# A change to a kernel

A Trainium2 kernel in raw Bass. Each change is traced through the code before it is run; then its result is given, and at the end why.

## The inputs

From the reference program:

~~~python
D_MODEL = 1024
BATCH = 1
SEQ = 256
DEPTH = 1
DEC_BATCH = 1
DEC_SEQ = 1024
PAST_LEN = 256
GRID_W = 64
N_HEADS = 8
HEAD_DIM = 64
V_DIM = 2 * HEAD_DIM
ATTN_WIDTH = N_HEADS * V_DIM
D_HYENA = D_MODEL // 2
HYENA_ORDER = 2
FILTER_EMB = 33
FILTER_HIDDEN = 64
D_FF = 4 * D_MODEL
ROPE_THETA = 10000.0
EPS = 1e-6
Q_BLOCK = 128
DECAY_TARGET = 1e-2
FAST_DECAY_PCT = 0.3
SLOW_DECAY_PCT = 1.5
Q_COLS = N_HEADS * 2 * HEAD_DIM
K_COLS = N_HEADS * 2 * HEAD_DIM
V_COLS = N_HEADS * V_DIM
HY_COLS = 3 * D_HYENA
GATE_COLS = 2 * D_MODEL
IN_COLS = Q_COLS + K_COLS + V_COLS + HY_COLS + GATE_COLS
SPLITS = (Q_COLS, Q_COLS + K_COLS, Q_COLS + K_COLS + V_COLS, Q_COLS + K_COLS + V_COLS + HY_COLS)
kernel_name = "diff_hyena_prefix_dit_step"
~~~

The reference program's inputs, by name, type and shape:

~~~text
x_prompt: float32 [1, 256, 1024]
x_sample: float32 [1, 1024, 1024]
cache_k: float32 [1, 1, 256, 8, 2, 64]
cache_v: float32 [1, 1, 256, 8, 128]
c: float32 [1, 1024]
c_ctx: float32 [1024]
w_ada: float32 [1, 1024, 6144]
b_ada: float32 [1, 6144]
norm1_g: float32 [1, 1024]
norm2_g: float32 [1, 1024]
w_in: float32 [1, 1024, 6656]
lam_q1: float32 [1, 64]
lam_k1: float32 [1, 64]
lam_q2: float32 [1, 64]
lam_k2: float32 [1, 64]
attn_subln_g: float32 [1, 128]
conv_w: float32 [1, 3, 1536]
conv_b: float32 [1, 1536]
filt_w1: float32 [1, 33, 64]
filt_b1: float32 [1, 64]
filt_w2: float32 [1, 64, 64]
filt_b2: float32 [1, 64]
filt_w3: float32 [1, 64, 2048]
filt_freq: float32 [1, 64]
hy_bias: float32 [1, 2, 512]
w_br_attn: float32 [1, 1024, 1024]
w_br_hy: float32 [1, 512, 1024]
w_out: float32 [1, 1024, 1024]
w_up: float32 [1, 1024, 4096]
w_down: float32 [1, 4096, 1024]
final_g: float32 [1024]
~~~

## The kernel

This version passes the check below. Parts that the changes do not touch are left out, as marked.

~~~python
from contextlib import ExitStack, contextmanager
import math
import numpy as np
import concourse.bass as bass
from concourse import mybir
F32 = mybir.dt.float32
F32R = mybir.dt.float32r
ALU = mybir.AluOpType
ACT = mybir.ActivationFunctionType
AX = mybir.AxisListType
P = 128
D = 1024
KD = D // P
CTX, LAT, PAST = 256, 1024, 256
T = CTX + LAT
TT = T // P
SEGS = [(0, CTX), (CTX, LAT)]
CHUNKS = [(0, 256), (256, 512), (768, 512)]
NC = len(CHUNKS)
BANKS = 2 * NC
# ... lines 21 to 33 left out
class Room:
# ... lines 35 to 42 left out
    def over(self, name, offset, shape, dt=F32):
        return self.nc.alloc_sbuf_tensor_at(f"{self.name}_{name}", shape, dt, offset=offset)
    def sem(self, name):
        self.sems.append(self.nc.alloc_semaphore(name=f"{self.name}_{name}"))
        return self.sems[-1]
# ... lines 48 to 59 left out
def products(pe, out, w_hi, w_lo, x_hi, x_lo, first, last, loose=False):
    pe.matmul(out, w_hi, x_hi, start=first, stop=False, skip_group_check=loose)
    pe.matmul(out, w_hi, x_lo, start=False, stop=False, skip_group_check=loose)
    return pe.matmul(out, w_lo, x_hi, start=False, stop=last, skip_group_check=loose)
def tiles(c):
    at, m = CHUNKS[c]
# ... lines 66 to 69 left out
CTX_Q, LAT_Q = CTX // P, LAT // P
UNITS = CTX_Q + LAT_Q
KEYS = CTX + PAST + LAT
KEY_LAT = CTX + PAST
# ... lines 74 to 80 stand in the diff
    LOAD_LATE = {0: 2, 5: 1, 6: 2, 7: 1, 8: 1, 10: 2, 11: 1, 12: 1, 15: 1, 16: 1, 17: 1}
    assert sum(ADA_AT) + sum(ADA_LATE.values()) == WITH_ADA == sum(ADA_AT) + sum(LOAD_LATE.values())
    V_ORDER = [(n, t) for n in range(NB) for group in value_groups(n) for t in group]
    QK_O = N_QK * NC
    AHEAD = 2
    with stage(nc, "hd") as st:
        st.clears = True
        first_at = st.place()
        raw = [st.sb(f"raw{s}", [P, KD, P]) for s in range(2)]
        assert st.place() == ahead_at[0]
        st.sb("ahead0", [P, 2 * KD * P])
        assert st.place() == ahead_at[1]
# ... lines 93 to 95 left out
        w_hi, w_lo = (ahead + [later[f"w{x}{s}"] for s in (2, 3)] for x, ahead in (("hi", ahead_hi), ("lo", ahead_lo)))
# ... lines 97 to 107 left out
        next_at = first_weights_at(first_at)
        size = 4 * KD * P
        assert qk_at <= next_at and next_at + 6 * size <= free_to
        next_raw = [st.over(f"nextraw{j}", next_at + j * size, [P, KD, P]) for j in range(2)]
# ... lines 112 to 117 stand in the diff
        (hi_done, lo_done, out_mm, quarter, evac, tables_in, cache_in, new_k_out, prep, rotated, part_h, part_l,
         part_out, cond_in, sigm, silu, ada_dot, fin) = (st.sem(n) for n in (
            "hi_done", "lo_done", "out_mm", "quarter", "evac", "tables_in", "cache_in", "new_k_out", "prep", "rotated",
            "part_h", "part_l", "part_out", "cond_in", "sigm", "silu", "ada_dot", "fin"))
# ... lines 122 to 129 left out
        def _(sp):
# ... lines 131 to 153 left out
            for n in range(N_QK):
# ... lines 155 to 159 left out
                sp.wait_ge(evac, (n + 1) * NC)
# ... lines 161 to 197 left out
        def _(act):
            def weights(j):
                act.wait_ge(raw_in[j % 2], 16 * ((j - AHEAD) // 2 + 1))
                if QUARTERS <= j < N_QK + QUARTERS:
                    act.wait_ge(out_mm, NC * (j - QUARTERS + 1))
# ... lines 203 to 206 left out
                act.activation(w_hi[j % QUARTERS][:], raw[j % 2][:], ACT.Copy).then_inc(hi_done, 1)
# ... lines 208 to 217 left out
            for n in range(N_QK):
# ... lines 219 to 224 left out
                for c, (at, m) in enumerate(CHUNKS):
                    to = at + PAST if n % 2 and c else at
                    act.wait_ge(out_mm, n * NC + c + 1)
                    act.activation(qk[n % 2][:, to:to + m], bank[(n * NC + c) % 8][:, 0:m], ACT.Copy
# ... lines 229 to 238 left out
        def _(pool):
            def weights(j):
                pool.wait_ge(hi_done, j + 1 - AHEAD)
                pool.tensor_tensor(w_lo[j % QUARTERS][:], raw[j % 2][:], w_hi[j % QUARTERS][:], ALU.subtract
                                   ).then_inc(lo_done, 1)
            def rotate(n):
# ... lines 245 to 252 left out
                pool.tensor_tensor(qk[s][:, at], qk[s][:, at], swp[s][:], ALU.add).then_inc(rotated, 1)
# ... lines 254 to 267 left out
        def _(pe):
            for n in range(N_QK):
                s = n % QUARTERS
                if n >= AHEAD:
                    pe.wait_ge(lo_done, n + 1 - AHEAD)
                for c, (at, m) in enumerate(CHUNKS):
                    o = n * NC + c
# ... lines 275 to 280 stand in the diff
            wv_hi, wv_lo = ([w[s][:].rearrange("p (k x) c -> p k (x c)", k=2) for s in range(QUARTERS)]
                            for w in (w_hi, w_lo))
            o = QK_O
            for n in range(NB):
                for group in value_groups(n):
                    pe.wait_ge(evac, o + len(group) - 8)
                    for kq in range(QUARTERS):
                        if group[0] == 0:
                            pe.wait_ge(lo_done, N_QK + n * QUARTERS + kq + 1 - AHEAD)
                        for x, t in enumerate(group):
                            tok = slice(t * P, (t + 1) * P)
                            for kk in range(2):
                                k = 2 * kq + kk
                                mm = products(pe, bank[(o + x) % 8][:], h_hi[:, k, tok], h_lo[:, k, tok],
# ... lines 295 to 301 left out
        def _(dve):
            def lower(n):
                dve.wait_ge(part_h, n + 1)
                dve.tensor_tensor(part_lo[:, 0:width(n)], qk[n % 2][:], part_hi[:, 0:width(n)], ALU.subtract
                                  ).then_inc(part_l, 1)
            def modulation(n):
                dve.wait_ge(wa_in[n % 2], 16 * (n // 2 + 1))
                for seg in range(2):
                    if n or seg:
                        dve.wait_ge(ada_dot, 2 * n + seg)
# ... lines 312 to 317 stand in the diff
            for n in range(N_QK):
                if n >= 2:
                    lower(n - 2)
                for x in range(sum(ADA_AT[:n]), sum(ADA_AT[:n + 1])):
                    modulation(x)
            for n in (N_QK - 2, N_QK - 1):
                lower(n)
# ... lines 325 to 333 left out
            for s in range(2):
                m = dve.tensor_tensor(g.mod[:, FIRST_ADA:ADA_U, s], mod2[:, :, s], g.bada[:, FIRST_ADA:ADA_U],
                                      ALU.add)
# ... lines 337 to 354 left out
def stage_attention(nc, g, h_hi, h_lo, w_hi, w_lo, l0_all, ss_all):
    N = U_U + G_U
    OUTS = N * NC
    FIRST_OUTS = NC
# ... lines 359 to 367 left out
    for part, to in enumerate((slice(CTX, CTX + FOURTH), slice(CTX + 2 * FOURTH - 1, CTX + FOURTH - 1, -1),
                               slice(CTX + 3 * FOURTH, CTX + 4 * FOURTH),
                               slice(CTX + 3 * FOURTH - 1, CTX + 2 * FOURTH - 1, -1))):
# ... lines 371 to 373 left out
    with stage(nc, "at") as st:
# ... lines 375 to 382 left out
        st.sb("first", [P, 4 * KD * P])
# ... lines 384 to 396 left out
        raw_in, qk_in, v_in, gate_out, o_stored, qk, maxed, exped = ([st.sem(f"{n}{s}") for s in range(2)] for n in (
            "raw_in", "qk_in", "v_in", "gate_out", "o_stored", "qk", "maxed", "exped"))
        (hi_done, lo_done, out_mm, evac, cw_in, cleared, middle, left, convolved, conv_out, small, combined, turned,
         moved, pv, o_out, o_squared, hy_v_in) = (st.sem(n) for n in (
# ... lines 401 to 409 left out
        def _(sp):
# ... lines 411 to 425 left out
            for u in range(STEPS):
# ... lines 427 to 430 left out
                if n is not None and n >= U_U:
                    sp.wait_ge(evac, NC * (n + 1))
# ... lines 433 to 456 left out
        def _(pool):
# ... lines 458 to 464 left out
            def weights(j):
                pool.wait_ge(hi_done, j + 1 - AHEAD)
                pool.tensor_tensor(w_lo[j % 2][:], raw[j % 2][:], w_hi[j % 2][:], ALU.subtract).then_inc(lo_done, 1)
# ... lines 468 to 477 left out
        def _(pe):
            def projection():
                for n in range(N):
                    if n >= AHEAD:
                        pe.wait_ge(lo_done, n + 1 - AHEAD)
                    for c, (at, m) in enumerate(THIRDS):
                        if n or c:
                            pe.wait_ge(evac, n * NC + c)
# ... lines 486 to 551 left out
        def _(act):
            def weights(j):
                act.wait_ge(raw_in[j % 2], 16 * ((j - AHEAD) // 2 + 1))
                if j >= 2:
                    act.wait_ge(out_mm, NC * (j - 1))
                act.activation(w_hi[j % 2][:], raw[j % 2][:], ACT.Copy).then_inc(hi_done, 1)
# ... lines 558 to 572 left out
            def weigh_middle(n):
# ... lines 574 to 577 left out
                act.wait_ge(evac, NC * (n + 1))
# ... lines 579 to 625 left out
        def _(dve):
# ... lines 627 to 633 left out
            def combine(u):
# ... lines 635 to 644 left out
                dve.scalar_tensor_tensor(out=a[:, 0:nk], in0=e[1][:, 0:nk], scalar=coef[:], in1=e[0][:, 0:nk],
                                         op0=ALU.mult, op1=ALU.add).then_inc(combined, 1)
            def weigh_left(n):
                dve.wait_ge(middle, n + 1)
                for col, to, m in PIECES[n]:
                    ins = dve.scalar_tensor_tensor(out=conv[:, to], in0=pad[n % 2][:, col - 1:col - 1 + m],
                                                   scalar=cw[:, n, 0:1], in1=conv[:, to], op0=ALU.mult, op1=ALU.add)
                ins.then_inc(left, 1)
            def weigh_right(n):
                dve.wait_ge(left, n + 1)
                for col, to, m in PIECES[n]:
                    ins = dve.scalar_tensor_tensor(out=conv[:, to], in0=pad[n % 2][:, col + 1:col + 1 + m],
                                                   scalar=cw[:, n, 2:3], in1=conv[:, to], op0=ALU.mult, op1=ALU.add)
# ... lines 658 to 684 left out
LAT_FT, CTX_FT = LAT // P, CTX // P
FTILES = LAT_FT + CTX_FT
HALF_T = [LAT // 2 // P, CTX // 2 // P]
# ... lines 688 to 707 left out
    return (ctx + [(LAT_FT, 2)] + [(j, c) for j in odd for c in range(2)] + [(1, 2)]
            + [(j, c) for j in even for c in range(2)])
def filter_runs():
    out = []
# ... lines 712 to 717 stand in the diff
ADA_N = 256
ADA_K = 4
ADA_BLOCKS = FIRST_ADA * P // ADA_N
# ... lines 721 to 723 left out
def stage_head(nc, g, h_hi, h_lo, h_at):
# ... lines 725 to 744 left out
    with stage(nc, "fd") as st:
# ... lines 746 to 755 left out
        at = h_at
# ... lines 757 to 771 left out
        assert at + 2 * HT * half <= h_at + 2 * KD * row
        x_row = [st.over(f"xrow{k}", h_at + (KD + k) * row, [P, T]) for k in range(KD)]
# ... lines 774 to 777 left out
        at = x_at + 4 * NL * CH
# ... lines 779 to 791 left out
        mod_bank = st.bank("mod")
# ... lines 793 to 796 left out
        (net_in, cond_in, w3_in, late_in, decay_c, decay_l, cleared, made_const, sig, done, lam_mm, lam_e, fb_done, net_mm,
         net_pre, net_y, net_h, w3_sum, w3_h, w3_l, f_h, f_l) = (st.sem(x) for x in (
            "net_in", "cond_in", "w3_in", "late_in", "decay_c", "decay_l", "cleared", "made_const", "sig", "done", "lam_mm",
            "lam_e", "fb_done", "net_mm", "net_pre", "net_y", "net_h", "w3_sum", "w3_h", "w3_l", "f_h", "f_l"))
        (taps, mixed, made, split_hi, spec_mm, scaled, crossed, step_done, ada_mm, ada_row, ada_turn, mod_done, a_done,
         nothing) = (st.sem(x) for x in (
            "taps", "mixed", "made", "split_hi", "spec_mm", "scaled", "crossed", "step_done", "ada_mm", "ada_row",
            "ada_turn", "mod_done", "a_done", "nothing"))
        (squared, token_sums, var_done, std_done, rstd_done, spread, r_done, xa_done, shifted, h_h, h_l) = (
            st.sem(x) for x in ("squared", "token_sums", "var_done", "std_done", "rstd_done", "spread", "r_done", "xa_done",
                                "shifted", "h_h", "h_l"))
        low0 = [st.sem(f"low0_{p}") for p in range(PAIRS)]
        low1_ctx, low1_odd, low1_even = (st.sem(f"low1_{n}") for n in ("ctx", "odd", "even"))
        stream_in = [st.sem(f"stream_in{s}") for s in range(STREAM)]
        ada_in = [st.sem(f"ada_in{s}") for s in range(2)]
        row_in = [st.sem(f"row_in{k}") for k in range(KD)]
        tab_in = [st.sem(f"tab_in{s}") for s in range(TAB_SLOTS)]
        stored = [st.sem(f"stored{s}") for s in range(OB)]
        w_in, w_split, w_low = st.sem("w_in"), st.sem("w_split"), st.sem("w_low")
        bias_in = st.sem("bias_in")
        slot = H * half
        w_raw = [st.over(f"wraw{j}", x_at + (NL + H) * half + 4 * KD * P * j, [P, KD, P]) for j in range(2)]
        w_at = [x_at + slot, x_at + 2 * slot]
        w_hi, w_lo = ([st.over(f"w{x}{j}", w_at[j] + i * 4 * KD * P, [P, KD, P], F32R) for j in range(2)]
# ... lines 821 to 830 left out
        def home(o, p):
            return eo[PAIR_HOME[PAIR_ORDER.index((o, p))]]
# ... lines 833 to 856 left out
        def unit_end(m):
            return m // M * R + RUN_AT[m % M + 1]
# ... lines 859 to 896 left out
        def _(sp):
# ... lines 898 to 954 left out
            for u in range(CTX_UNITS, M):
# ... lines 956 to 960 left out
                if u >= ROWS_FROM and u != ODD_UNITS:
                    sp.wait_ge(made, len(PAIR_ORDER))
                    k = 2 * (u - ROWS_FROM - (u > ODD_UNITS))
                    for k in range(k, min(k + 2, KD)):
                        sp.dma_start(x_row[k][:], g.d["xT"][k]).then_inc(row_in[k], 16)
# ... lines 966 to 974 left out
        def _(pool):
            def load_table(m):
                used = slice(0, len(operands(m % M)))
# ... lines 978 to 985 stand in the diff
                pool.wait_ge(split_hi, i + 1)
                pool.tensor_tensor(lo_of(x), src, hi_of(x), ALU.subtract).then_inc(low, 1)
            def first_lows(p):
                for i in range(FIRST_AT[p], FIRST_AT[p + 1]):
                    lower(i, low0[p])
# ... lines 991 to 1002 left out
            for u in range(CTX_UNITS, M):
                next_table(u)
                if u == CTX_UNITS + 1:
                    for i in range(CTX_AT, ODD_AT):
                        lower(i, low1_ctx)
                if ODD_UNITS <= u < ODD_UNITS + 4:
                    at = ODD_AT + 2 * (u - ODD_UNITS)
                    for i in range(at, at + 2):
                        lower(i, low1_odd)
            for u in range(M):
                next_table(M + u)
                for i in range(EVEN_AT + 2 * u, min(EVEN_AT + 2 * u + 2, len(SPLITS))):
                    lower(i, low1_even)
                if u >= ODD_UNITS and u - ODD_UNITS < len(POOL_LOWS):
                    k = POOL_LOWS[u - ODD_UNITS]
                    pool.wait_ge(h_h, k + 1)
                    pool.tensor_tensor(h_lo[:, k], x_row[k][:], h_hi[:, k], ALU.subtract).then_inc(h_l, 1)
            for j in range(2):
                pool.wait_ge(w_split, j + 1)
                pool.tensor_tensor(w_lo[j][:], w_raw[j][:], w_hi[j][:], ALU.subtract).then_inc(w_low, 1)
# ... lines 1023 to 1025 left out
        def _(pe):
# ... lines 1027 to 1077 left out
            def unit(m):
# ... lines 1079 to 1092 left out
                for i, part in enumerate(parts):
# ... lines 1094 to 1098 left out
                    mm.then_inc(spec_mm, 1)
# ... lines 1100 to 1167 left out
        def _(act):
# ... lines 1169 to 1189 left out
            def first_split(p):
                act.wait_ge(made, PAIR_ORDER.index((0, p)) + 1)
# ... lines 1192 to 1196 left out
            def scale(x):
                act.wait_ge(spec_mm, x + 1)
# ... lines 1199 to 1204 left out
            def odd_split(p):
                act.wait_ge(made, PAIR_ORDER.index((1, p)) + 1)
# ... lines 1207 to 1209 left out
            def shift(k):
# ... lines 1211 to 1219 left out
                act.wait_ge(shifted, POOL_LOWS.index(k) + 1)
                act.activation(h_hi[:, k], dst[:], ACT.Copy).then_inc(h_h, 1)
# ... lines 1222 to 1275 left out
            act.wait_ge(made, PAIR_ORDER.index((1, 0)) + 1)
# ... lines 1277 to 1283 left out
            act.wait_ge(spec_mm, ODD_DONE)
# ... lines 1285 to 1296 left out
            act.wait_ge(spec_mm, R)
# ... lines 1298 to 1301 left out
            for u in range(CTX_UNITS, M):
# ... lines 1303 to 1309 left out
                if u == M - 3:
                    act.wait_ge(w_in, 32)
                    for j in range(2):
                        act.activation(w_hi[j][:], w_raw[j][:], ACT.Copy).then_inc(w_split, 1)
        @block.vector
        def _(dve):
# ... lines 1316 to 1325 left out
            def sine_argument(n, i):
# ... lines 1327 to 1329 left out
                step(dve.tensor_scalar(n_[:, cols], y[:, cols], 1 / (2 * math.pi), ROUND, ALU.mult, ALU.add))
                step(dve.tensor_scalar(n_[:, cols], n_[:, cols], -ROUND, None, ALU.add))
                step(dve.scalar_tensor_tensor(out=y[:, cols], in0=n_[:, cols], scalar=-TWO_PI_HI, in1=y[:, cols],
                                              op0=ALU.mult, op1=ALU.add))
                step(dve.scalar_tensor_tensor(out=y[:, cols], in0=n_[:, cols], scalar=-TWO_PI_LO, in1=y[:, cols],
                                              op0=ALU.mult, op1=ALU.add))
                dve.tensor_scalar(y[:, cols], y[:, cols], PI_F, -PI_F, ALU.min, ALU.max).then_inc(net_y, 1)
            def w3_sums(o):
                dve.tensor_tensor(w3[0:HID, o], w3_raw[0:HID, 0, o], w3_raw[0:HID, 1, o], ALU.add)
# ... lines 1339 to 1343 left out
            def pair(s):
# ... lines 1345 to 1359 left out
                if lat:
# ... lines 1361 to 1368 left out
                    for i in range(2):
                        dve.tensor_tensor(out[:, 2 * i], t[:, 2 * i], t[:, 2 * i + 1], ALU.add)
# ... lines 1371 to 1383 left out
            def modulations():
                for s in range(2):
                    ins = dve.tensor_tensor(g.mod[:, 0:FIRST_ADA, s], pm[:, :, s], g.bada[:, 0:FIRST_ADA], ALU.add)
# ... lines 1387 to 1389 left out
                for s in range(2):
                    ins = dve.scalar_tensor_tensor(out=a[:, :, s], in0=g.mod[:, KD:2 * KD, s], scalar=1.0, in1=g.n1[:],
                                                   op0=ALU.add, op1=ALU.mult)
                ins.then_inc(a_done, 1)
            def cross(m):
# ... lines 1395 to 1397 left out
                dve.wait_ge(spec_mm, x + 1)
# ... lines 1399 to 1402 left out
                dve.scalar_tensor_tensor(out=ob[x % OB][:], in0=bank_of(x)[:], scalar=wf[:, w:w + 1], in1=high[:],
                                         op0=ALU.mult, op1=ALU.add)
                w, op = (w, ALU.subtract) if c == 0 else (FTILES + w, ALU.add)
                dve.scalar_tensor_tensor(out=high[:], in0=bank_of(x)[:], scalar=wf[:, w:w + 1], in1=high[:],
                                         op0=ALU.mult, op1=op).then_inc(crossed, 1)
            def multiply(k):
                dve.wait_ge(row_in[k], 16)
                for s, (at, m) in enumerate(SEGS):
                    x = x_row[k][:, at:at + m]
                    ins = dve.scalar_tensor_tensor(out=x, in0=x, scalar=a[:, k, s:s + 1], in1=acc[:, at:at + m],
                                                   op0=ALU.mult, op1=ALU.mult)
# ... lines 1414 to 1420 stand in the diff
                ins.then_inc(h_l, 1)
            dve.wait_ge(net_in, 64)
            dve.tensor_scalar(fb[:], vec[:, 0:2], vec[:, 2:3], None, ALU.mult).then_inc(fb_done, 1)
            dve.wait_ge(sig, 1)
# ... lines 1425 to 1429 left out
            const(dve.tensor_reduce(lam_s[:], lam_p[:], AX.X, ALU.add))
# ... lines 1431 to 1436 left out
            const(dve.scalar_tensor_tensor(out=g.neg_lam[:], in0=lam_x[:, 1:2], scalar=-LAM_INIT, in1=lam_x[:, 0:1],
                                           op0=ALU.add, op1=ALU.subtract))
# ... lines 1439 to 1457 left out
            dve.tensor_scalar(r[:], p_sum, 1.0 / D, EPS, ALU.mult, ALU.add).then_inc(var_done, 1)
# ... lines 1459 to 1482 left out
            cross(M + ODD_UNITS + 1)
            lower(0)
            cross(M + ODD_UNITS + 2)
# ... lines 1486 to 1493 stand in the diff
    if tile < HALF_T[0]:
        at = CTX + mirror * (LAT // 2) + tile % 2 * FOURTH + tile // 2 * P
    else:
        at = mirror * (CTX // 2) + (tile - HALF_T[0]) * P
    return slice(at, at + P)
def folded_columns(mirror, tile):
    if tile >= HALF_T[0]:
        at = (tile - HALF_T[0]) * P
# ... lines 1502 to 1505 left out
    first = LAT // 2 - 1 - tile // 2 * P if tile % 2 else tile // 2 * P
    if mirror:
        first = LAT - 1 - first
    first += CTX
    return slice(first, first + P) if tile % 2 == mirror else slice(first, first - P, -1)
# ... lines 1511 to 1543 left out
def stage_hyena(nc, g, z, v_at):
    JOBS = [(mirror, tile) for tile in range(HT) for mirror in range(2)]
    LAT_JOBS = 2 * HALF_T[0]
    with stage(nc, "hy") as st:
# ... lines 1548 to 1569 left out
        (runs, folded, fold_hi, fold_lo, fwd_read, g_ready, g_hi, g_lo, p_copied, even_read, butterflied, odd_low, q_read,
         zdone, v_turned, z_moved, x1_in, x1_turned, early_in, gs_low) = (st.sem(x) for x in names)
        tab_in = [st.sem(f"tab_in{s}") for s in range(TAB_SLOTS)]
        spec_in = [st.sem(f"spec_in{s}") for s in range(2)]
# ... lines 1574 to 1606 left out
        def _(pe):
# ... lines 1608 to 1639 left out
            def forward(o, x, c, tiles, last):
# ... lines 1641 to 1644 left out
                first = 0 if j < LAT_FT else HALF_T[0]
# ... lines 1646 to 1674 left out
            def inverse(o, i, x):
# ... lines 1676 to 1692 left out
                for out, g_tiles, first, last in n_runs:
                    for tile in g_tiles:
                        if i == 0 or i == HALF_T[0]:
                            pe.wait_ge(gs_low if half else g_lo, o * FTILES + F_ORDER.index(tile) + 1)
# ... lines 1697 to 1821 left out
        def _(dve):
            def fold(n):
# ... lines 1824 to 1830 left out
                dve.tensor_tensor(scr[n % 2][:, 0], z[0][:, i], z[1][:, i], ALU.add)
# ... lines 1832 to 1840 left out
            def even_sums(o, pair):
# ... lines 1842 to 1847 left out
                for k, read in enumerate((a_c, b_s)):
                    dve.wait_ge(p_copied, 5 * o + 2 * pair + k + 1)
                    dve.tensor_tensor(sums[2 * k], read[:], p_sb[k][:], ALU.add)
# ... lines 1851 to 1853 left out
            def odd_tile(o, i):
                n = o * HT + i
                b_p, b_q = (bank[b] for b in ODD_BANKS[o][i])
                if i == HALF_T[0]:
                    dve.wait_ge(runs, (o + 1) * RUNS)
                    dve.wait_ge(p_copied, 5 * o + 5)
                    dve.tensor_tensor(z[0][:, i], p_sb[0][:], b_q[:], ALU.add)
# ... lines 1861 to 1864 left out
                dve.tensor_tensor(z[0][:, i], b_p[:], sums[i % 2], ALU.add)
                dve.tensor_tensor(q, b_q[:], sums[2 + i % 2], ALU.add).then_inc(q_read, 1)
                dve.wait_ge(q_read, n + 1)
                dve.tensor_tensor(z[1][:, i], z[0][:, i], q, ALU.subtract)
                dve.tensor_tensor(z[0][:, i], z[0][:, i], q, ALU.add).then_inc(butterflied, 1)
# ... lines 1870 to 1878 left out
            for o in range(2):
                for x in range(FTILES):
# ... lines 1881 to 1898 left out
                    dve.tensor_tensor(w[:, 2], w[:, 2], w[:, 3], ALU.add).then_inc(g_ready, 1)
# ... lines 1900 to 1925 left out
def stage_merge(nc, g, z, z_at, l0_all, ss_all, early_at, x2, o_first):
# ... lines 1927 to 1934 left out
    WIDE_TO = (FROM + NC) * G
    FILL = [("h", c) for c in range(NC)] + [("a", k) for k in range(HEADS)]
    with stage(nc, "mg") as st:
        st.clears = True
# ... lines 1939 to 1950 left out
        raw, w_hi, w_lo = (w_raw0, w_raw1), (w_hi0, w_hi1), (w_lo0, w_lo1)
        gate = [st.over(f"gate{s}", first_at + s * 8 * T, [P, 2, T]) for s in range(2)]
        m_at = [z_at + 4 * T * k for k in range(4)] + [oh_at, raw0_at, x2_at, first_at]
        m_row = [st.over(f"m{k}", at, [P, T]) for k, at in enumerate(m_at)]
# ... lines 1955 to 1960 left out
        bank = [[st.bank(f"{x}{c}") for c in range(NC)] for x in "ah"]
        turn_bank = [st.bank(f"t{i}") for i in range(2)]
        oh_bank = bank[0] + bank[1][:1]
        wide = turn_bank + bank[0]
# ... lines 1965 to 1970 stand in the diff
        oh_turned, oh_gated, oh_h, oh_l, small, stdd, scaled_act, scaled_dve, o_turned, o_h, o_l = (
            st.sem(x) for x in ("oh_turned", "oh_gated", "oh_h", "oh_l", "small", "stdd", "scaled_act", "scaled_dve",
                                "o_turned", "o_h", "o_l"))
        block = st.block()
# ... lines 1975 to 1981 left out
        def _(sp):
            def load_w(n, s):
                sp.dma_start(raw[s][:], g.d["w_br"][n]).then_inc(raw_in[s], 16)
            def load_gates(n, s):
                for h in range(2):
                    sp.dma_start(gate[s][:, h], g.gatesT[h * KD + n]).then_inc(gate_in[s], 16)
# ... lines 1988 to 1999 left out
            for n in range(KD):
# ... lines 2001 to 2004 left out
                if n + 2 < KD:
                    sp.wait_ge(summed, NC * (n + 1))
                    load_gates(n + 2, s)
            sp.wait_ge(mm, NC * (KD - 1))
            sp.dma_start(next_raw[:], g.d["w_tail"][0]).then_inc(next_in, 16)
        @block.scalar
        def _(act):
            def weights(n):
                s = n % 2
                act.wait_ge(raw_in[s], 16 * (n // 2 + 1))
                if n >= 2:
                    act.wait_ge(mm, NC * (n - 1))
                act.activation(w_hi[s][:], raw[s][:], ACT.Copy).then_inc(hi_done, 1)
            def gates(n):
                s = n % 2
                act.wait_ge(gate_in[s], 32 * (n // 2 + 1))
                act.activation(gate[s][:], gate[s][:], ACT.Sigmoid).then_inc(sig, 1)
# ... lines 2022 to 2061 left out
        def _(pool):
            def weights(n):
                pool.wait_ge(hi_done, n + 1)
                pool.tensor_tensor(w_lo[n % 2][:], raw[n % 2][:], w_hi[n % 2][:], ALU.subtract).then_inc(lo_done, 1)
            weights(0)
            weights(1)
            for n in range(KD):
                for c, (at, m) in enumerate(CHUNKS):
                    pool.wait_ge(gated, n * NC + c + 1)
# ... lines 2071 to 2087 stand in the diff
                for i, (r, n) in enumerate(GROUP_OF):
                    q = h * G + i
                    if r < BY_ACT or h < ALL_ACT:
                        pe.wait_ge(scaled_act, h + 1)
# ... lines 2092 to 2101 left out
            def part(n, k, c):
                s = n % 2
                at, m = CHUNKS[c]
                return products(pe, bank[k < CHT][c][:, 0:m], w_hi[s][:, k], w_lo[s][:, k], o_hi[:, k, at:at + m],
                                o_lo[:, k, at:at + m], k in (0, CHT), k in (CHT - 1, K - 1))
            def fill(kind, x):
# ... lines 2108 to 2112 left out
                for c in range(NC):
# ... lines 2114 to 2131 left out
            for n in range(1, KD):
                pe.wait_ge(lo_done, n + 1)
                for c in range(NC):
                    pe.wait_ge(gated, (n - 1) * NC + c + 1)
# ... lines 2136 to 2139 left out
        def _(dve):
# ... lines 2141 to 2151 left out
            def lower(h):
                for i, (r, n) in enumerate(GROUP_OF):
                    q = h * G + i
                    cols = slice(r * P, (r + n) * P)
                    dve.wait_ge(o_h, q + 1)
                    dve.scalar_tensor_tensor(out=o_lo[:, CHT + h, cols], in0=turn_at[q][:, 0:n * P],
                                             scalar=g.subln[:], in1=o_hi[:, CHT + h, cols], op0=ALU.mult,
                                             op1=ALU.subtract).then_inc(o_l, 1)
            dve.tensor_tensor(e2[:], l0_all[:], l0_all[:], ALU.mult).then_inc(small, 1)
            dve.wait_ge(small, 1)
            dve.scalar_tensor_tensor(out=var[:], in0=e2[:], scalar=EPS * VD, in1=ss_all[:], op0=ALU.mult, op1=ALU.add
# ... lines 2163 to 2178 left out
            for h in range(HEADS):
                if ALL_ACT <= h + 1 < HEADS:
                    scale_units(h + 1)
                lower(h)
            for n in range(KD):
                dve.wait_ge(sig, n + 1)
                for c, (at, m) in enumerate(CHUNKS):
                    dve.wait_ge(mm, n * NC + c + 1)
                    for h in range(2):
# ... lines 2188 to 2193 stand in the diff
QUAD_SEG = [1, 0, 1, 1]
NQ = len(QUADS)
MID = T // 2
PARTS_OF = [(0, 2), (1, 3)]
OUT_BANKS = 5
GEMM_BANKS = 4
W_SLOTS = 4
GT = 4
GROUPS = FF // P // GT
PAIRS_UP = FF // P // 2
# ... lines 2204 to 2209 left out
def up_products():
    begun = [(0, i, g) for i in (1, 2) for g in range(2)]
    first = [(0, i, 0) for i in (5, 6, 3, 7, 4)]
# ... lines 2213 to 2219 left out
    return begun + first + early + second + rest[:-len(last)] + last, parts + rest
def down_jobs():
    jobs = []
    for i in range(GROUPS):
# ... lines 2224 to 2226 left out
        else:
            jobs += [(GT * i + n // 2, n, c) for n in range(KD) for c in range(NC)]
    return jobs
def stage_tail(nc, g, from_at, m_row, rows_to, next_at, next_raw, next_hi, next_lo):
    OUTS, DOWNS = out_jobs(), down_jobs()
    UPS, EMPTIED = up_products()
    N_OUT = 3 * KD
# ... lines 2234 to 2236 left out
    FIRST_LAST = len(DOWNS) - NC * KD
# ... lines 2238 to 2245 left out
    with stage(nc, "tl") as st:
# ... lines 2247 to 2251 left out
        w_at = second_at + KD * row
        slot = 8 * KD * P
        assert rows_to == x_at and next_at == w_at + slot + 3 * slot // 2
        st.sb("space", [P, (w_at + 5 * slot - base) // 4])
# ... lines 2256 to 2281 left out
        raw = [st.over(f"raw{s}", w_at + s * 4 * KD * P, [P, KD, P]) for s in range(2)]
        slot_at = [w_at + slot * (1 + s) for s in range(W_SLOTS)]
        w_hi, w_lo = ([st.over(f"w{x}{s}", slot_at[s] + i * 4 * KD * P, [P, KD, P], F32R) for s in range(W_SLOTS)]
# ... lines 2285 to 2310 left out
        raw_in = [st.sem(f"raw_in{s}") for s in range(2)]
        x_in, hi_done, lo_done, m_h, m_l, mm, added, sq_done, summed, sums, var_done, std_done, rstd_done, diag_done = (
            st.sem(x) for x in ("x_in", "hi_done", "lo_done", "m_h", "m_l", "mm", "added", "sq_done", "summed", "sums",
                                "var_done", "std_done", "rstd_done", "diag_done"))
        spread, xm_done, shifted, first_h, first_l, t_made, late_h, a_done = (st.sem(x) for x in (
            "spread", "xm_done", "shifted", "first_h", "first_l", "t_made", "late_h", "a_done"))
        sq_read = st.sem("sq_read")
        x1_out = [st.sem(f"x1_out{s}") for s in range(3)]
        low = {n: st.sem(f"low_{n}") for n in ("b22", "t1", "t2", "t3", "t4")}
        gh_done, gl_done, sums_made, up_mm, copied, rectified, mixed, made, squared = (st.sem(x) for x in (
            "gh_done", "gl_done", "sums_made", "up_mm", "copied", "rectified", "mixed", "made", "squared"))
        u_stored = [[st.sem(f"u_stored{r}{p}") for p in range(2)] for r in range(2)]
        row_in = [st.sem(f"row_in{k}") for k in range(KD)]
        u_in = [[st.sem(f"u_in{s}{k}") for k in range(GT)] for s in range(2)]
        u_h, u_l, u_l2, down_mm, f_added, scaled, stored = (
            st.sem(x) for x in ("u_h", "u_l", "u_l2", "down_mm", "f_added", "scaled", "stored"))
# ... lines 2327 to 2333 left out
        def weight_slot(j):
            if j < 2:
                return (next_hi, next_lo) if j == 0 else (w_hi1, w_lo1)
            return w_hi[j % W_SLOTS], w_lo[j % W_SLOTS]
# ... lines 2338 to 2359 left out
        def _(sp):
# ... lines 2361 to 2370 left out
            def keep(n, cols, sem):
                sp.dma_start(g.x1[n, :, cols], x1[:, n, cols]).then_inc(sem, 16)
# ... lines 2373 to 2430 left out
            first = N_OUT + 2 * PAIRS_UP
# ... lines 2432 to 2441 left out
            sp.wait_ge(stored, 16 * NC * KD)
        @block.scalar
        def _(act):
# ... lines 2445 to 2459 left out
            def down_weights(j):
# ... lines 2461 to 2469 left out
                act.activation(w_hi[j % W_SLOTS][:], raw[j % 2][:], ACT.Copy).then_inc(hi_done, 1)
# ... lines 2471 to 2487 left out
            def square(q):
# ... lines 2489 to 2494 left out
                elif q >= 2:
                    act.wait_ge(summed, q - 1)
# ... lines 2497 to 2501 left out
            def shift(c, k):
                act.wait_ge(xm_done, c * KD + k + 1)
                act.activation(x1[:, k, quad(c)], x1[:, k, quad(c)], ACT.Identity,
                               bias=g.mod[:, SHIFT2 + k, QUAD_SEG[c]:QUAD_SEG[c] + 1]).then_inc(shifted, 1)
# ... lines 2506 to 2510 left out
            def late_upper(name, p):
# ... lines 2512 to 2516 left out
                else:
                    act.wait_ge(t_made, 4 * p + ("t1", "t2", "t3", "t4").index(name) + 1)
# ... lines 2519 to 2561 left out
            def final_square(y, n, cols):
                act.wait_ge(f_added, FIRST_LAST + y + 1)
                if y >= 2:
                    act.wait_ge(summed, SUMS + y - 1)
# ... lines 2566 to 2569 left out
            for k in range(KD):
                for c in (0, 1):
                    act.activation(m_hi[c][:, k], m_row[k][:, quad(c)], ACT.Copy).then_inc(m_h, 1)
                if k == 2:
                    out_weights(1)
            for i, k in enumerate(M_LATE):
                for c in (2, 3):
                    act.activation(m_hi[c][:, k], m_row[k][:, quad(c)], ACT.Copy).then_inc(m_h, 1)
# ... lines 2578 to 2719 left out
        def _(pe):
# ... lines 2721 to 2728 left out
            def token_sums(norm, q, after, at):
                pe.wait_ge(summed, after)
# ... lines 2731 to 2852 left out
        def _(dve):
            def out_add(x):
# ... lines 2855 to 2857 left out
                dve.scalar_tensor_tensor(out=x1[:, n, quad(c)], in0=bank[x % OUT_BANKS][:, 0:QUADS[c][1]],
                                         scalar=g.mod[:, GATE1 + n, s:s + 1], in1=x1[:, n, quad(c)],
                                         op0=ALU.mult, op1=ALU.add).then_inc(added, 1)
            def sum_up(q):
# ... lines 2862 to 2864 left out
                if q in (0, KD, 2 * KD):
                    dve.tensor_copy(acc[:, cols], src).then_inc(summed, 1)
                else:
                    dve.wait_ge(summed, q)
                    dve.tensor_tensor(acc[:, cols], acc[:, cols], src, ALU.add).then_inc(summed, 1)
            def scale_of(q, at):
# ... lines 2871 to 2873 left out
                dve.tensor_scalar(var[:, norm, at], src[:, at], 1.0 / D, EPS, ALU.mult, ALU.add).then_inc(var_done, 1)
# ... lines 2875 to 2909 left out
            def late_lower(name, p):
# ... lines 2911 to 2913 left out
                dve.wait_ge(late_h, 5 * p + ("b22", "t1", "t2", "t3", "t4").index(name) + 1)
                dve.tensor_tensor(lo, src, hi, ALU.subtract).then_inc(low[name], 1)
            def weight_sums(q):
# ... lines 2917 to 2927 left out
                dve.tensor_tensor(s1, a21, a22, ALU.add).then_inc(sums_made, 1)
# ... lines 2929 to 2938 left out
            def empty(job):
# ... lines 2940 to 2949 left out
                dve.tensor_tensor(out, up_bank[i][p][:, 0:w], tmp[:, r, quad(p)], ALU.add).then_inc(mixed, 1)
# ... lines 2951 to 2966 left out
            def down_add(x):
# ... lines 2968 to 2972 left out
                else:
                    dve.wait_ge(f_added, x - NC * KD + 1)
                dve.scalar_tensor_tensor(out=x2[n][:, columns(c)], in0=down_bank[x % GEMM_BANKS][:, 0:m],
                                         scalar=g.mod[:, GATE2 + n, s:s + 1], in1=x2[n][:, columns(c)],
                                         op0=ALU.mult, op1=ALU.add).then_inc(f_added, 1)
            def final_sum(y, cols, first):
                dve.wait_ge(sq_done, SQ1 + y + 1)
                if first:
                    dve.tensor_copy(facc[:, cols], fsq[:, y % 2, cols]).then_inc(summed, 1)
                else:
                    dve.wait_ge(summed, SUMS + y)
                    dve.tensor_tensor(facc[:, cols], facc[:, cols], fsq[:, y % 2, cols], ALU.add).then_inc(summed, 1)
# ... lines 2985 to 2993 left out
            for s in range(2):
                ins = dve.scalar_tensor_tensor(out=a[:, :, s], in0=g.mod[:, SCALE2:SCALE2 + KD, s], scalar=1.0,
                                               in1=g.n2[:], op0=ALU.add, op1=ALU.mult)
            ins.then_inc(a_done, 1)
            for k in range(KD):
                for c in (0, 1):
                    dve.wait_ge(m_h, 2 * k + c + 1)
                    dve.tensor_tensor(m_lo[c][:, k], m_row[k][:, quad(c)], m_hi[c][:, k], ALU.subtract).then_inc(m_l, 1)
            dve.wait_ge(a_done, 1)
            for i, k in enumerate(M_LATE):
                for c in (2, 3):
                    dve.wait_ge(m_h, 2 * KD + 2 * i + c - 1)
                    dve.tensor_tensor(m_lo[c][:, k], m_row[k][:, quad(c)], m_hi[c][:, k], ALU.subtract).then_inc(m_l, 1)
# ... lines 3007 to 3090 left out
            for x in range(len(DOWNS)):
                j, n, c = DOWNS[x]
                if x < FIRST_LAST:
                    if x % (NC * KD) == (2 if x >= NC * KD else 15) and j // GT + 1 < GROUPS:
# ... lines 3095 to 3108 left out
            final_sum(NC * KD - 1, columns(C_ORDER[-1]), False)
            scale_of(NQ + NC - 1, tiles(C_ORDER[-1]))
            for k in range(KD):
                finish(NC - 1, k)
def build(nc, d, scratch="Internal"):
# ... lines 3114 to 3128 left out
    with stage(nc, "all") as st:
# ... lines 3130 to 3134 left out
        g.mod = st.sb("mod", [P, ADA_U, 2])
        g.subln, g.neg_lam = st.sb("subln", [P, 1]), st.sb("neglam", [P, 1])
        l0_all, ss_all = (st.sb(n, [P, HEADS * UNITS]) for n in ("l0", "ss"))
        with stage(nc, "h") as hs:
            h_at = hs.place()
# ... lines 3140 to 3146 stand in the diff
            z = [zs.sb(n, [P, HT, CH]) for n in ("F", "M")]
            early = stage_hyena(nc, g, z, v_at)
            handed = stage_merge(nc, g, z, z_at, l0_all, ss_all, *early)
        stage_tail(nc, g, z_at, *handed)
# ... lines 3151 to 3306 left out
~~~

## The check

Each version is built for the chip and then run in the instruction-level simulator with its race detector on. The run must end, and the outputs must be finite and agree with the reference within bounds. A version can fail by a data race, a semaphore race, a deadlock, NaN or inf, wrong values, a read of memory that it has not written, or a refusal by the build. The simulator fills memory that was never written with NaN and refuses most reads of bytes that still belong to an earlier tile.

## Change 1, to the kernel above

~~~diff
--- before.py
+++ after.py
@@ -74,7 +74,7 @@
 def value_groups(n):
     singles = range(4, 6) if n == 0 else range(4, TT)
     return [(0, 1, 2, 3)] + [(t,) for t in singles] + ([(6, 7, 8, 9)] if n == 0 else [])
-def stage_heads(nc, g, h_hi, h_lo, ahead_at, ahead_hi, ahead_lo):
+def stage_heads(nc, g, h_hi, h_lo, h_at, ahead_at, ahead_hi, ahead_lo):
     WITH_ADA = ADA_U - FIRST_ADA
     ADA_AT = [2] * 2 + [1] * (N_QK - 2)
     ADA_LATE = {4: 1, 5: 1, 6: 3, 10: 4, 14: 1, 15: 1, 16: 1, 17: 1, 18: 1}
@@ -112,6 +112,8 @@
         next_hi, next_lo = ([st.over(f"next{x}{j}", next_at + (2 + 2 * i + j) * size, [P, KD, P], F32R)
                              for j in range(2)] for i, x in enumerate(("hi", "lo")))
         next_in, next_split, next_low = st.sem("next_in"), st.sem("next_split"), st.sem("next_low")
+        late_row = {k: st.over(f"xrow{k}", h_at + (KD + k) * 4 * T, [P, T]) for k in LATE_LOWS}
+        late_low = st.sem("late_low")
         bank = [st.bank(f"b{i}") for i in range(8)]
         raw_in, wa_in, swp_in = ([st.sem(f"{x}{s}") for s in range(2)] for x in ("raw_in", "wa_in", "swp_in"))
         v_stored = [st.sem(f"vstored{s}") for s in range(4)]
@@ -275,6 +277,8 @@
                     if o >= 8:
                         pe.wait_ge(evac, o - 7)
                     for k in range(KD):
+                        if n == 0 and c == 1 and k in LATE_LOWS:
+                            pe.wait_ge(late_low, LATE_LOWS.index(k) + 1)
                         mm = products(pe, bank[o % 8][:, 0:m], w_hi[s][:, k], w_lo[s][:, k], h_hi[:, k, at:at + m],
                                       h_lo[:, k, at:at + m], k == 0, k == KD - 1)
                     mm.then_inc(out_mm, 1)
@@ -312,6 +316,9 @@
                     dve.scalar_tensor_tensor(out=prod[:, seg], in0=wa[n % 2][:], scalar=1.0, in1=cond[:, seg],
                                              op0=ALU.mult, op1=ALU.mult, accum_out=mod2[:, n, seg:seg + 1]
                                              ).then_inc(ada_dot, 1)
+            for k in LATE_LOWS:
+                dve.scalar_tensor_tensor(out=h_lo[:, k, CTX:T], in0=late_row[k][:, CTX:T], scalar=g.mod[:, k, 1:2],
+                                         in1=h_hi[:, k, CTX:T], op0=ALU.add, op1=ALU.subtract).then_inc(late_low, 1)
             dve.wait_ge(sigm, 1)
             dve.tensor_tensor(cond[:], cond[:], prod[:], ALU.mult).then_inc(silu, 1)
             dve.wait_ge(silu, 1)
@@ -712,6 +719,7 @@
     for u, (j, c) in enumerate(filter_units()):
         out += [(u, "only")] if j >= LAT_FT or c == 2 else [(u, "odd"), (u, "even")]
     return out
+LATE_LOWS = (2, 4, 6, 7)
 STREAM = 3
 STRIPS = 4
 SUM_N = T // STRIPS
@@ -978,8 +986,8 @@
                 pool.dma_start(tab[m % TAB_SLOTS][:, :, used], g.d["filt_tab"][m % M][:, :, used]
                                ).then_inc(tab_in[m % TAB_SLOTS], 16)
             def next_table(u):
-                pool.wait_ge(spec_mm, unit_end(u))
                 if u + TAB_SLOTS < 2 * M:
+                    pool.wait_ge(spec_mm, unit_end(u))
                     load_table(u + TAB_SLOTS)
             def lower(i, low):
                 src, x = SPLITS[i]
@@ -1414,7 +1422,7 @@
                 ins.then_inc(xa_done, 1)
             def lower(k):
                 dve.wait_ge(h_h, k + 1)
-                for s, (at, m) in enumerate(SEGS):
+                for s, (at, m) in enumerate(SEGS[:1] if k in LATE_LOWS else SEGS):
                     ins = dve.scalar_tensor_tensor(out=h_lo[:, k, at:at + m], in0=x_row[k][:, at:at + m],
                                                    scalar=g.mod[:, k, s:s + 1], in1=h_hi[:, k, at:at + m], op0=ALU.add,
                                                    op1=ALU.subtract)
@@ -1486,8 +1494,8 @@
             lower(2)
             cross(M + ODD_UNITS + 3)
             lower(4)
+            lower(6)
             cross(M + ODD_UNITS + 4)
-            lower(6)
             lower(7)
     return w_at, w_hi, w_lo
 def stored_columns(mirror, tile):
@@ -1965,6 +1973,7 @@
         turn_at = [wide[q % len(wide)] if q < WIDE_TO else turn_bank[q % 2] for q in range(HEADS * G)]
         raw_in, gate_in = ([st.sem(f"{n}{s}") for s in range(2)] for n in ("raw_in", "gate_in"))
         next_in, next_split, next_low = st.sem("next_in"), st.sem("next_split"), st.sem("next_low")
+        last_sum = st.sem("last_sum")
         o_in = [st.sem(f"o_in{h}") for h in range(ON_Z, HEADS)]
         hi_done, lo_done, sig, mm, gated, summed = (
             st.sem(x) for x in ("hi_done", "lo_done", "sig", "mm", "gated", "summed"))
@@ -2071,17 +2080,16 @@
                     gt = gate[n % 2]
                     if c == 0 and n in (KD - 3, KD - 2):
                         pool.wait_ge(lo_done, n + 2)
-                    elif c == 0 and n == KD - 1:
-                        pool.wait_ge(summed, NC * n)
-                    pool.tensor_tensor(m_row[n][:, at:at + m], gt[:, 0, at:at + m], gt[:, 1, at:at + m], ALU.add
-                                       ).then_inc(summed, 1)
+                    if n < KD - 1:
+                        pool.tensor_tensor(m_row[n][:, at:at + m], gt[:, 0, at:at + m], gt[:, 1, at:at + m], ALU.add
+                                           ).then_inc(summed, 1)
                     if (n, c) == (KD - 1, 1):
                         pool.wait_ge(next_split, 1)
                         pool.tensor_tensor(next_lo[:], next_raw[:], next_hi[:], ALU.subtract).then_inc(next_low, 1)
                 if n + 2 < KD:
                     weights(n + 2)
             pool.wait_ge(next_low, 1)
-            pool.wait_ge(summed, NC * KD)
+            pool.wait_ge(summed, NC * (KD - 1))
         @block.tensor
         def _(pe):
             def heads(h):
@@ -2188,6 +2196,14 @@
                         part = gate[n % 2][:, h, at:at + m]
                         a = dve.tensor_tensor(part, part, bank[h][c][:, 0:m], ALU.mult)
                     a.then_inc(gated, 1)
+                    if n == KD - 1:
+                        if c == 0:
+                            dve.wait_ge(summed, NC * n)
+                        dve.wait_ge(gated, n * NC + c + 1)
+                        gt = gate[n % 2]
+                        dve.tensor_tensor(m_row[n][:, at:at + m], gt[:, 0, at:at + m], gt[:, 1, at:at + m], ALU.add
+                                          ).then_inc(last_sum, 1)
+            dve.wait_ge(last_sum, NC)
     return m_row, first_at + 4 * T, next_at, next_raw, next_hi, next_lo
 C_ORDER = (1, 2, 0)
 QUADS = [(256, 384), (0, 256), (896, 384), (640, 256)]
@@ -3140,7 +3156,7 @@
             h_hi = hs.sb("hi", [P, KD, T], F32R)
             h_lo = hs.sb("lo", [P, KD, T], F32R)
             ahead = stage_head(nc, g, h_hi, h_lo, h_at)
-            first = stage_heads(nc, g, h_hi, h_lo, *ahead)
+            first = stage_heads(nc, g, h_hi, h_lo, h_at, *ahead)
             v_at = stage_attention(nc, g, h_hi, h_lo, *first, l0_all, ss_all)
         with stage(nc, "z") as zs:
             z_at = zs.place()
~~~

### Trace

1. Hunks in order.
 - `stage_heads` gains `h_at`.
 - It makes `late_row[k]` at `h_at + (KD + k) * 4 * T` for k in LATE_LOWS, and a semaphore `late_low`.
 - PE waits on `late_low` at n = 0, c = 1.
 - DVE gains four subtractions into `h_lo[:, k, CTX:T]`, before `dve.wait_ge(sigm, 1)`.
 - `LATE_LOWS = (2, 4, 6, 7)` is a module name.
 - Pool `next_table` waits on `spec_mm` only when it loads.
 - DVE `lower(k)` in `stage_head` does only the context part for late k.
 - `lower(6)` moves ahead of `cross(M + ODD_UNITS + 4)`.
 - In `stage_merge` the last row's sum moves from Pool to DVE, with a new `last_sum`; Pool's last wait becomes `NC * (KD - 1)`.
 - The caller passes `h_at`.

2. What is at `late_row[k]`? `h_hi` starts at `h_at` and holds KD*T*4 = 8*1280*4 = 40960 bytes per partition. `h_lo` follows, and `h_lo[:, k]` starts at h_at + 40960 + 5120k. `late_row[k]` starts at h_at + (8 + k)*5120, the same byte. `x_row[k]` is at `h_at + (KD + k) * row`; a [P, T] float row is 5120 bytes, so `row` is taken as that (its line is left out). The late subtraction is therefore in place: input and output have the same start and the same step, and the existing `lower(k)` has the same overlap. A shifted overlap, which the Trainium skill's Vector engine page warns of, does not occur.

3. Who writes those bytes, and under which name? The row's DMA and `multiply(k)` write them through stage_head's `x_row[k]`. The new read uses another handle at the same address, with no write under the new name. Does anything replace the bytes in between? `lower(k)` for k = 2 now writes columns 0:256 only, so 256:1280 still hold the multiplied row. The new handle is an `alloc_sbuf_tensor_at` placement, not a pool tile with a release. `st.sb("ahead0", ...)` likewise places a name on bytes whose weights are then read through the older handles, so placing a name does not by itself blank contents. Whether the simulator ties raw bytes to a name is not printed. By address the bytes are written and finite. This remains a modest risk.

4. Is the arithmetic the same? Old `lower(k)` with s = 1 computes x_row + g.mod[:, k, 1:2] - h_hi on columns 256:1280. The new line has the same scalar column, slice and op0/op1. `h_hi[:, k]` is signalled by `h_h`, and DVE has waited for k + 1 in `lower(k)`. Output is still F32R through `h_lo`; all operands are SBUF and start at partition 0. Legal.

5. Are the late writes ordered with PE? CHUNKS[0] is (0, 256), exactly the context, so c = 0 reads only columns that the old stage finished. At c = 1, k = 2 waits for 1, k = 4 for 2, k = 6 for 3, k = 7 for 4. DVE produces them in that order with one increment each. k = 0, 1, 3 and 5 need no wait: DVE's `lower(0)` still covers both segments, and 1, 3 and 5 are the rows that no DVE `lower` call names; POOL_LOWS itself is left out. At c = 2 and for every later n, PE is past value 4 in its own queue. Concurrent c = 0 reads (bytes 0 to 1023 of the row) and late writes (1024 to 5119) are disjoint. DVE needs nothing from PE before these four instructions, so no cycle arises.

6. Is the first late DVE instruction ordered after the previous stage? It has no wait, but PE at n = 0 also reads `h_hi` and `h_lo` with no wait, as the printed lines show, so the order must come from the stage boundary; its body is left out. `late_low` finishes at 4 and PE waits for 4 before the stage ends.

7. `next_table`: which waits go? Only those with u + TAB_SLOTS >= 2M, at the tail of the second pass. Formerly Pool passed `unit_end(2M - 1)` before writing `w_lo`. Now `w_lo[j]` is ordered by `w_split`, and `w_lo` lies beside `w_hi` at `w_at[j] + 4 * KD * P`. Could PE still read that slot? ACT writes `w_hi[j]` in the same slot at u == M - 3, before the last units, so the passing code already needs at least the `w_hi` part dead there. `slot = H * half`; whether one slot is exactly one operand cannot be formed, since H and `half` are left out. Both parts total 8*1024 = 8192 bytes. `w_lo` follows ACT's own waits through `w_split`, so if the slot retires as a unit, nothing races.

8. Other Pool work near the removed waits: the even lows run at 2 per u from u = 0 and still wait on `split_hi`. The row lows wait on `h_h` and write `h_lo[:, k]`, the bytes of `x_row[k]` itself. Neither depends on the last table waits as far as the lines show.

9. `lower(6)` before `cross(M + ODD_UNITS + 4)`: it waits `h_h` for 7, that is ACT's shift of row 6. If ACT needed that cross first, a cycle would exist. ACT's loop (1303 to 1309) and the waits in `scale` (1199 to 1204) are left out. `lower(4)` already sits one cross earlier with a count of 5; the new order asks two more shifts before the same cross. Nothing printed closes or proves a cycle, so a small deadlock risk stays.

10. Merge: `summed` now reaches 7*3 = 21. SP waits `NC * (n + 1)` for n at most 5, so 18; Pool ends at 21; DVE waits `NC * n` = 21 at n = 7. All are reachable. ACT's lines are left out, but before the change Pool waited `next_split` ahead of the (7, 2) sum, so ACT's split could not have needed 24.

11. Why the wait for 21? `m_at[7]` is `first_at`, the place of `gate[0][:, 0]`, read by Pool's row 6 sums. DVE's wait at c == 0 keeps that write behind them. `gate[1]`, holding row 7, starts at first_at + 8T, while `m_row[7]` ends at first_at + 4T. No overlap with the sources.

12. Does DVE read gated values safely? At c = 0 it waits gated 22, at c = 1 23, at c = 2 24, each set by the h = 1 product; the h = 0 product precedes it, and Pool formerly relied on the same count. The Trainium skill's Vector page says that a same-engine read right after a write can be stale and that such a semaphore removes this; it is there. Pool's row 6 needs gated up to 21, given before DVE blocks on `summed`, and lo_done 8, whose weights(7) Pool issued at the end of n = 5. No cycle. `dve.wait_ge(last_sum, NC)` closes the three sums before the tail reads `m_row[7]`.

13. Weighing: no printed line gives a certain fault. The likeliest trouble would be the renamed read of `late_row` (step 3), then the moved `lower(6)` (step 9), then `w_lo` (step 7). The riskiest new access is the in-place late write against PE's reads, closed by `pe.wait_ge(late_low, LATE_LOWS.index(k) + 1)`. The forecast is that the version should pass.

Verdict before the run: it passes the check (chance of passing: 73 in 100).

### Result

The version read memory that it had not written, or went out of bounds.

~~~text
RuntimeError: Attempt to read data for sbuf tensor hd_xrow2_1743 (id: 120) accessed memory that's potentially conflicting with
  - fd_xrow2_66 (line 44, 
~~~

## Trying a fix

Step 3's renamed-read risk came true: `hd_xrow2_1743` (id 120) is `late_row[2]`; `fd_xrow2_66`, made at `over`'s line 44, still owns the bytes. The message is cut after "line 44,". All four late rows need stage_head's `x_row` handles, passed on as `w_hi` already is.

~~~diff
--- before.py
+++ after.py
@@ -75,5 +75,5 @@
     singles = range(4, 6) if n == 0 else range(4, TT)
     return [(0, 1, 2, 3)] + [(t,) for t in singles] + ([(6, 7, 8, 9)] if n == 0 else [])
-def stage_heads(nc, g, h_hi, h_lo, h_at, ahead_at, ahead_hi, ahead_lo):
+def stage_heads(nc, g, h_hi, h_lo, late_row, ahead_at, ahead_hi, ahead_lo):
     WITH_ADA = ADA_U - FIRST_ADA
     ADA_AT = [2] * 2 + [1] * (N_QK - 2)
@@ -113,5 +113,4 @@
                              for j in range(2)] for i, x in enumerate(("hi", "lo")))
         next_in, next_split, next_low = st.sem("next_in"), st.sem("next_split"), st.sem("next_low")
-        late_row = {k: st.over(f"xrow{k}", h_at + (KD + k) * 4 * T, [P, T]) for k in LATE_LOWS}
         late_low = st.sem("late_low")
         bank = [st.bank(f"b{i}") for i in range(8)]
@@ -1498,5 +1497,5 @@
             cross(M + ODD_UNITS + 4)
             lower(7)
-    return w_at, w_hi, w_lo
+    return x_row, w_at, w_hi, w_lo
 def stored_columns(mirror, tile):
     if tile < HALF_T[0]:
@@ -3157,5 +3156,5 @@
             h_lo = hs.sb("lo", [P, KD, T], F32R)
             ahead = stage_head(nc, g, h_hi, h_lo, h_at)
-            first = stage_heads(nc, g, h_hi, h_lo, h_at, *ahead)
+            first = stage_heads(nc, g, h_hi, h_lo, *ahead)
             v_at = stage_attention(nc, g, h_hi, h_lo, *first, l0_all, ss_all)
         with stage(nc, "z") as zs:
~~~

The late subtraction now reads columns 256 to 1279 through the handle that the DMA and `multiply` wrote, and only columns 0 to 255 have since been taken over by `h_lo`. `w_hi` and `w_lo` already cross the same stage boundary as handles, so that is likely allowed. No count or space changes. What remains is a fault hidden behind this one, such as one in the merge's last sums. Chance of passing: 86 in 100.

The patched version passed the check.

The run confirms that reading through stage_head's `x_row` ends the refusal, and the late subtractions stay in the change. The patch settles ownership for the check: the arithmetic and columns are as before, and so is the address if `row`, whose line is left out, is `4 * T`. The dropped table waits and the merge sums were not tested alone.

## Why change 1 failed

The deciding rule is the check's own: most reads of bytes that still belong to an earlier tile are refused, and this read was one of them. Before the change, `lower(k)` read both segments inside `stage_head` through the handle that had written them. Only the checker objects: by the code the columns and arithmetic stay the same, and the repair moves no data. A chip has no tensor names; no chip run is shown.

The trace in hindsight. Step 3 went wrong. It asked the right question, stated that there is "no write under the new name", and then set it aside: "This remains a modest risk."

It leaned on `st.sb("ahead0", ...)` as a sign that placing a name does not blank contents. But that name is not shown being read: the weights are read through `ahead_hi` and `ahead_lo`, handles passed in from the stage that wrote them. The example therefore gave no support for a read through the new name. Its sentence "Whether the simulator ties raw bytes to a name is not printed" missed a printed line: the section on the check already said that the simulator refuses most reads of bytes that still belong to an earlier tile.

Step 13 ranked this risk first, yet its "no printed line gives a certain fault" falls with step 3, and so does its forecast of a pass. It also named the in-place late write as the riskiest new access, while the access that was refused is the late read. Its lesser doubts, the moved `lower(6)` and the dropped `next_table` waits, stand unchanged in the patched version, so neither broke the check.

To carry over. When a change reads data through a tensor newly placed over bytes that another tensor wrote, check under which handle the bytes were last written: this simulator refuses most reads while the bytes still belong to the earlier tensor, even when address and values are right. Read through the writer's handle, or write the bytes through the new tensor before reading them.
